# A change to a kernel

A Trainium2 kernel in Tile. Each change is traced through the code before it is run; then its result is given, and at the end why.

## The inputs

From the reference program:

~~~python
D_MODEL = 1024
BATCH = 1
SEQ = 1024
DEPTH = 2
N_META = 16
D_MIX = D_MODEL
ATTN_WIDTH = D_MIX // 2
CONV_CH = D_MIX - ATTN_WIDTH
N_ATTN_HEADS = 4
V_HEAD_DIM = ATTN_WIDTH // N_ATTN_HEADS
HEAD_DIM = V_HEAD_DIM // 2
QK_WIDTH = N_ATTN_HEADS * 2 * HEAD_DIM
IN_WIDTH = 2 * QK_WIDTH + ATTN_WIDTH + 2 * CONV_CH
CONV_WIDTH = 31
D_FF = -(-8 * D_MODEL // (3 * 256)) * 256
ROPE_THETA = 10000.0
Q_BLOCK = 128
NORM_EPS = 1e-5
kernel_name = "hybrid_diffattn_conformer_conv_swiglu"
_drawn_inputs = setup_inputs
def setup_inputs(seed: int = 0) -> dict:
    key = jax.random.key(seed)
    ks = jax.random.split(key, 20)
    f = jnp.float32
    nrm = lambda k, shape, s: jax.random.normal(k, shape, f) * s
    return {
        "x": nrm(ks[0], (BATCH, SEQ, D_MODEL), 1.0),
        "meta_tokens": nrm(ks[1], (N_META, D_MODEL), 1.0),
        "norm1_g": 1.0 + nrm(ks[2], (DEPTH, D_MODEL), 0.02),
        "w_in": nrm(ks[3], (DEPTH, D_MODEL, IN_WIDTH), D_MODEL ** -0.5),
        "b_glu": nrm(ks[4], (DEPTH, 2 * CONV_CH), 0.02),
        "conv_w": nrm(ks[5], (DEPTH, CONV_WIDTH, CONV_CH), CONV_WIDTH ** -0.5),
        "conv_b": nrm(ks[6], (DEPTH, CONV_CH), 0.02),
        "conv_ln_g": 1.0 + nrm(ks[7], (DEPTH, CONV_CH), 0.02),
        "conv_ln_b": nrm(ks[8], (DEPTH, CONV_CH), 0.02),
        "lam_q1": nrm(ks[9], (DEPTH, HEAD_DIM), 0.1),
        "lam_k1": nrm(ks[10], (DEPTH, HEAD_DIM), 0.1),
        "lam_q2": nrm(ks[11], (DEPTH, HEAD_DIM), 0.1),
        "lam_k2": nrm(ks[12], (DEPTH, HEAD_DIM), 0.1),
        "subln_g": 1.0 + nrm(ks[13], (DEPTH, V_HEAD_DIM), 0.02),
        "w_out": nrm(ks[14], (DEPTH, D_MIX, D_MODEL), D_MIX ** -0.5),
        "norm2_g": 1.0 + nrm(ks[15], (DEPTH, D_MODEL), 0.02),
        "w_gate_up": nrm(ks[16], (DEPTH, D_MODEL, 2 * D_FF), D_MODEL ** -0.5),
        "w_down": nrm(ks[17], (DEPTH, D_FF, D_MODEL), D_FF ** -0.5),
        "final_g": 1.0 + nrm(ks[18], (D_MODEL,), 0.02),
    }
def setup_inputs(seed=0):
    import zlib
    import numpy as np
    out = dict(_drawn_inputs(seed))
    spreads = {}
    factors = {'b_glu': 4.189,
     'conv_ln_g': 4.256,
     'conv_ln_b': 4.811,
     'lam_q1': 4.018,
     'subln_g': 3.867,
     'norm2_g': 3.143,
     'final_g': 2.916}
    for name, (base, spread) in spreads.items():
        noise = np.random.default_rng([zlib.crc32(name.encode()), seed]).standard_normal(out[name].shape)
        drawn = base * np.exp(spread * noise) if base else spread * noise
        out[name] = __import__('jax').numpy.asarray(drawn.astype(out[name].dtype))
    for name, factor in factors.items():
        out[name] = (out[name] * factor).astype(out[name].dtype)
    return out
~~~

## The kernel

This version passes the check below.

~~~python
import math
from contextlib import ExitStack
from itertools import chain
import numpy as np
import concourse.bass as bass
import concourse.tile as tile
from concourse import mybir
F32 = mybir.dt.float32
F32R = mybir.dt.float32r
BF16 = mybir.dt.bfloat16
AF = mybir.ActivationFunctionType
ALU = mybir.AluOpType
AX = mybir.AxisListType
P = 128
META = 16
L = 1040
D = 1024
KD = D // P
DEPTH = 2
NH = 4
HD = 64
CCH = 512
CW = 31
DFF = 2816
NF = DFF // P
EPS = 1e-5
GROUPS = ((3, 3, 3, 3, 3, 3, 4), (3, 3, 3, 3, 3, 3, 4))
NQ = 9
KCH = ((0, 400), (400, 912), (912, 1040))
CH0 = ((0, 272), (272, 656), (656, 1040))
CH1 = ((16, 528), (528, 1040))
HALVES = ((0, 528), (528, 1040))
CHF = ((16, 528), (528, 784), (784, 1040))
CHL = ((0, 352), (352, 696), (696, 1040))
SW = 1056
WB = 16
TW = 520
LA = 2
PRODS = ("a11", "s3", "s2", "s1", "a12", "a22", "s4")
OCN = (0, 4, 1, 5, 2, 6, 3, 7)
RA = 2.0
DVEJ = (0, 1)
BGSTEP = 2300.0
AHEAD = 1
CB = 2
SB = 15
PS_BUFS = {"pj": 3, "sc": 3, "tr": 2}
TB = 5
S8 = 8
NS = L // S8
PC = {}
def _cols():
    c = 0
    for l in range(DEPTH):
        for name, n in (("g1", 8), ("g2", 8), ("bglu", 8), ("cb", 4), ("lg", 4), ("lb", 4),
                        ("sub", 1), ("cw", 4 * CW)):
            PC[name, l] = c
            c += n
    PC["fg"] = c
    return c + 8
NPAR = _cols()
def key_chunks(n):
    m = -(-n // 512)
    b = [2 * (j * n // (2 * m)) for j in range(m)] + [n]
    return list(zip(b, b[1:]))
def tok(i):
    return (0, META) if i == 0 else (META + P * (i - 1), META + P * i)
def build(tc, xT, w_in, w_out, w_gu, w_down, params, lams, ctab, consts, tabs, outT):
    nc = tc.nc
    V, S, G, T_ = nc.vector, nc.scalar, nc.gpsimd, nc.tensor
    ctx = ExitStack()
    pool = lambda name, bufs, **kw: ctx.enter_context(tc.tile_pool(name=name, bufs=bufs, **kw))
    cp = pool("cp", 1)
    hp = pool("hp", 1)
    wp = pool("wp", 2)
    sp = pool("sp", 1)
    tp = pool("tp", 1)
    dp = pool("dp", 1, space=bass.MemoryType.DRAM)
    pp = pool("pp", 4, space=bass.MemoryType.PSUM)
    uid = [0]
    def nm(s):
        uid[0] += 1
        return f"{s}{uid[0]}"
    def big(dt=F32):
        return sp.tile([P, SW], dt, tag="S", name=nm("S"), bufs=SB)
    def pair(dt=F32):
        return sp.tile([P, 2, L], dt, tag="ST", name=nm("ST"), bufs=2)
    def ptile():
        return sp.tile([P, L + 4], F32, tag="p", name=nm("p"), bufs=4)
    def accs():
        a, b = pair(), pair()
        return [a[:, 0], a[:, 1], b[:, 0], b[:, 1]] + [ptile()[:, :L] for _ in range(4)]
    def tmp(dt=F32):
        return tp.tile([P, TW], dt, tag="T", name=nm("T"), bufs=TB)
    def slot(dt=F32):
        return wp.tile([P, 4 * P], dt, tag="w", name=nm("w"), bufs=WB)
    phase = []
    def open_phase(name):
        phase.append(ExitStack())
        phase.append(phase[0].enter_context(tc.tile_pool(name=name, bufs=1, reuse_waits="tile")))
    def close_phase():
        phase.pop()
        phase.pop().close()
    def small(n=NQ):
        return tp.tile([P, 16], F32, tag="small", name=nm("s"), bufs=16)
    def ps(tag):
        return pp.tile([P, 512], F32, tag=tag, name=nm(tag), bufs=PS_BUFS[tag])
    par = cp.tile([P, NPAR], F32, name="par")
    con = cp.tile([P, 2 * P + 16], F32, name="con")
    ones = cp.tile([P, P], F32, name="ones")
    onem = cp.tile([P, P], F32, name="onem")
    hh = [hp.tile([P, L], F32R, name=f"hh{k}") for k in range(KD)]
    hl = [hp.tile([P, L], F32R, name=f"hl{k}") for k in range(KD)]
    V.memset(ones, 1.0)
    V.memset(onem, 1.0 / CCH)
    def accum_sq(sqacc, first, src, c0, c1):
        if first:
            S.activation(sqacc[:, c0:c1], src, AF.Square)
        else:
            q = tmp()
            S.activation(q[:, :c1 - c0], src, AF.Square)
            V.tensor_tensor(sqacc[:, c0:c1], sqacc[:, c0:c1], q[:, :c1 - c0], op=ALU.add)
    ident = con[:, 0:P]
    mask = con[:, P:2 * P]
    m16 = con[:, 2 * P:2 * P + 16]
    nc.sync.dma_start(par, params)
    def col(name, l, i=0, n=1):
        c = PC[name, l] if l is not None else PC[name]
        return par[:, c + i:c + i + n]
    def rsqrt_cols(sq, n, blocks=range(NQ)):
        i0, i1 = blocks[0], blocks[-1] + 1
        pst = ps("sc")
        ms = small()
        V.memset(ms, 1.0)
        for i in blocks:
            a, b = tok(i)
            T_.matmul(pst[:b - a, i:i + 1], lhsT=sq[:, a:b], rhs=ones[:, 0:1], start=True, stop=True)
        f0 = max(i0, 1)
        V.tensor_scalar(ms[:, f0:i1], pst[:, f0:i1], 1.0 / n, EPS, op0=ALU.mult, op1=ALU.add)
        if i0 == 0:
            V.tensor_scalar(ms[:META, 0:1], pst[:META, 0:1], 1.0 / n, EPS, op0=ALU.mult, op1=ALU.add)
        rc = small()
        G.tensor_tensor(rc[:, i0:i1], ms[:, i0:i1], mhalf[:, i0:i1], op=ALU.pow)
        return rc
    def spread(rc, blocks=range(NQ), out=None):
        r = big() if out is None else out
        for k0, k1 in KCH:
            bl = [i for i in blocks if k0 <= tok(i)[0] < k1]
            if not bl:
                continue
            pb = ps("sc")
            dg = tmp()
            for i in bl:
                a, b = tok(i)
                n_ = b - a
                V.tensor_scalar(dg[:n_, a - k0:b - k0], ident[:n_, :n_], rc[:n_, i:i + 1], None, op0=ALU.mult)
                T_.matmul(pb[:, a - k0:b - k0], lhsT=ones[:n_, :], rhs=dg[:n_, a - k0:b - k0],
                          start=True, stop=True)
            lo, hi = tok(bl[0])[0], tok(bl[-1])[1]
            S.activation(r[:, lo:hi], pb[:, lo - k0:hi - k0], AF.Copy)
        return r
    mhalf = cp.tile([P, 16], F32, name="mhalf")
    S.activation(mhalf, ones[:, :16], AF.Copy, scale=-0.5)
    def wsplit(src, kn, scale=None, where=None):
        w = []
        for b0 in range(0, kn, 4):
            b1 = min(kn, b0 + 4)
            n = (b1 - b0) * P
            raw = slot()
            rw = raw[:, :n]
            nc.sync.dma_start(rw, src[:, b0:b1, :].rearrange("p k n -> p (k n)"))
            if where is None:
                hi, lo = slot(F32R)[:, :n], slot(F32R)[:, :n]
            else:
                hi, lo = where[:, b0 * P:b1 * P], where[:, (kn + b0) * P:(kn + b1) * P]
            if scale is None:
                S.activation(hi, rw, AF.Copy)
                V.tensor_tensor(lo, rw, hi.bitcast(F32), op=ALU.subtract)
            else:
                S.activation(hi, rw, AF.Copy, scale=scale)
                V.scalar_tensor_tensor(lo, rw, scale, hi.bitcast(F32), op0=ALU.mult, op1=ALU.subtract)
            w += [(hi[:, k * P:(k + 1) * P], lo[:, k * P:(k + 1) * P]) for k in range(b1 - b0)]
        return w
    plan, made = [], {}
    def make_plan(sub_ts):
        for l in range(DEPTH):
            for b in range(20):
                plan.append((("in", l, b), (w_in[l, b], KD), False))
            for n in range(KD):
                plan.append((("oa", l, n), (w_out[l, n, :, 0:4, :], 4, sub_ts[l]), False))
            for n in OCN:
                plan.append((("oc", l, n), (w_out[l, n, :, 4:8, :], 4), False))
            f0 = 0
            for gi, gn in enumerate(GROUPS[l]):
                for n in range(KD):
                    end = l == DEPTH - 1 and gi == len(GROUPS[l]) - 1
                    plan.append((("dn", l, gi, n), (w_down[l, n, :, f0:f0 + gn, :], gn), end and n >= 4))
                f0 += gn
    made_n = [0]
    def make(i):
        while made_n[0] <= i:
            k, args, own = plan[made_n[0]]
            made[k] = wsplit(*args, where=big(F32R) if own else None)
            made_n[0] += 1
    def fetch(*key):
        i = [p[0] for p in plan].index(key)
        make(i)
        j = i + AHEAD
        if j < len(plan) and not (plan[j][0][0] == "dn" and plan[j][0][3] == 0):
            make(j)
        return made.pop(key)
    def prefetch(*key):
        make([p[0] for p in plan].index(key))
    def mm3(out, w, xs, c0, c1):
        n = len(xs)
        for q, (wi, xi) in enumerate(((0, 0), (0, 1), (1, 0))):
            for k in range(n):
                T_.matmul(out, lhsT=w[k][wi], rhs=xs[k][xi][:, c0:c1],
                          start=(q == 0 and k == 0), stop=(q == 2 and k == n - 1))
    def mm3_some(out, w, xs, c0, c1, ks, first, last):
        for k in ks:
            for q, (wi, xi) in enumerate(((0, 0), (0, 1), (1, 0))):
                T_.matmul(out, lhsT=w[k][wi], rhs=xs[k][xi][:, c0:c1],
                          start=(first and q == 0 and k == ks[0]), stop=(last and q == 2 and k == ks[-1]))
    hs = list(zip(hh, hl))
    def split(hi, lo, src):
        S.activation(hi, src, AF.Copy)
        V.tensor_tensor(lo, src, hi.bitcast(F32), op=ALU.subtract)
    def gsplit(hi, lo, src, g):
        S.activation(hi, src, AF.Copy, scale=g)
        V.scalar_tensor_tensor(lo, src, g, hi.bitcast(F32), op0=ALU.mult, op1=ALU.subtract)
    def tt(o, a, b, op):
        V.tensor_tensor(o, a, b, op=op)
    bg, credit = [], [0.0]
    def tick(c):
        credit[0] += c
        while credit[0] >= BGSTEP:
            credit[0] -= BGSTEP
            if bg:
                bg.pop(0)()
    def flush():
        while bg:
            bg.pop(0)()
    def weave(main, filler, ratio):
        tm = tf = 0.0
        for c in main:
            tm += c
            tick(c)
            while tf < tm * ratio:
                x = next(filler, None)
                if x is None:
                    break
                tick(x)
                tf += x
    def drain(*gens):
        for g in gens:
            for c in g:
                tick(c)
    def drain_n(g, n):
        for _ in range(n):
            tick(next(g, 0.0))
    pads, turns = [], [0, 0]
    def make_pads():
        pads[:] = [[phase[1].tile([P, P], F32, tag=f"pad{i}{j}", name=nm("pad")) for j in range(2)]
                   for i in range(2)]
        for t in pads[0] + pads[1]:
            G.memset(t, 0.0)
    def padded(which):
        turns[which] += 1
        return pads[which][turns[which] % 2]
    def project_qk(l, h, cosr, sinr, st, pre=None):
        if pre is None:
            wa = fetch("in", l, 3 * h)
            wb = fetch("in", l, 3 * h + 1)
        else:
            done = []
            for c0, c1 in CH0:
                done.append((ps("pj"), ps("tr")))
            lag = 2
            steps = [(i, k + lag * i) for i in range(2) for k in range(KD)]
            for i, k in sorted(steps, key=lambda t: (t[1], t[0])):
                k -= lag * i
                for q, (x, y) in enumerate(((0, 0), (0, 1), (1, 0))):
                    if True:
                        for c, (c0, c1) in enumerate(CH0):
                            T_.matmul(done[c][i][:, :c1 - c0], lhsT=pre[i][k][x],
                                      rhs=hs[k][y][:, c0:c1], start=(k == 0 and q == 0),
                                      stop=(k == KD - 1 and q == 2))
        st += [pair(F32R) for _ in range(2)]
        if pre is not None:
            ab = [big(), big()]
            for c, (c0, c1) in enumerate(CH0):
                for i in range(2):
                    S.activation(ab[i][:, c0:c1], done[c][i][:, :c1 - c0], AF.Copy)
        for c, (c0, c1) in enumerate(CH0):
            n = c1 - c0
            if pre is None:
                pa, pb = ps("pj"), ps("pj" if h else "tr")
                mm3(pa[:, :n], wa, hs, c0, c1)
            else:
                pa, pb = ab[0][:, c0:c1], ab[1][:, c0:c1]
            t = [tmp() for _ in range(4)]
            tt(t[0][:, :n], pa[:, :n], cosr[:, c0:c1], ALU.mult)
            tt(t[1][:, :n], pa[:, :n], sinr[:, c0:c1], ALU.mult)
            yield 10 * n
            if pre is None:
                mm3(pb[:, :n], wb, hs, c0, c1)
            tt(t[2][:, :n], pb[:, :n], sinr[:, c0:c1], ALU.mult)
            tt(t[3][:, :n], pb[:, :n], cosr[:, c0:c1], ALU.mult)
            tt(t[0][:, :n], t[0][:, :n], t[2][:, :n], ALU.subtract)
            tt(t[1][:, :n], t[1][:, :n], t[3][:, :n], ALU.add)
            for x in range(2):
                split(st[0][:, x, c0:c1], st[1][:, x, c0:c1], t[x][:, :n])
            yield 10 * n
    def make_stacks(st):
        stacks = []
        for c in range(2):
            q = slice(32 * c, 32 * c + 32)
            k = slice(64 + 32 * c, 96 + 32 * c)
            three = []
            for parts in (((0, q), (1, q)), ((0, k), (0, k)), ((1, k), (1, k))):
                s = big(F32R)
                for j, (x, rows) in enumerate(parts):
                    nc.sync.dma_start(s[64 * j:64 * j + 64, :L].bitcast(F32), st[x][rows].bitcast(F32))
                three.append(s)
            stacks.append(three)
        return stacks
    def project_v(l, h, rcol, out):
        wv = fetch("in", l, 3 * h + 2)
        v0 = padded(0)
        vv = big()
        out += [v0, vv]
        def turn(vT, c0, c1):
            s0 = max(c0, META)
            if c0 == 0:
                px = ps("tr")
                T_.transpose(px[:META, :P], vT[:, 0:META], ident)
                S.activation(v0[:META, :], px[:META, :P], AF.Copy, scale=rcol[:META, 0:1])
            px = ps("tr")
            for a in range(s0, c1, P):
                T_.transpose(px[:, a - s0:a - s0 + P], vT[:, a - c0:a - c0 + P], ident)
            for a in range(s0, c1, P):
                i = 1 + (a - META) // P
                S.activation(vv[:, a - META:a - META + P], px[:, a - s0:a - s0 + P], AF.Copy,
                             scale=rcol[:, i:i + 1])
        prev = None
        for c0, c1 in CH0:
            pv = ps("pj")
            mm3(pv[:, :c1 - c0], wv, hs, c0, c1)
            vT = tmp()
            S.activation(vT[:, :c1 - c0], pv[:, :c1 - c0], AF.Copy)
            if prev:
                turn(*prev)
            prev = (vT, c0, c1)
            yield 10 * (c1 - c0) + 300
        turn(*prev)
    def attention(l, h, stacks, v0, vv, nlam, cats, fin):
        q0 = 1 if l == DEPTH - 1 else 0
        oall = big()
        o0 = phase[1].tile([META, P], F32, tag="o0", name=nm("o0"), bufs=2)
        ss = small()
        zz = [small(), small()]
        V.memset(ss, 1.0)
        V.memset(zz[0], 1.0)
        def scores(i):
            qa, qb = tok(i)
            sz = qb - qa
            p = []
            for c in range(2):
                qs, kk, kl = stacks[c]
                pt = ptile()
                nch = 0
                for k0, k1 in key_chunks(qb):
                    n = k1 - k0
                    pc = ps("sc")
                    T_.matmul(pc[:sz, :n], lhsT=qs[:, qa:qb], rhs=kk[:, k0:k1], start=True, stop=False)
                    T_.matmul(pc[:sz, :n], lhsT=qs[:, qa:qb], rhs=kl[:, k0:k1], start=False, stop=True)
                    e = min(k1, qa)
                    if e > k0:
                        V.tensor_scalar(pt[:sz, k0:e], pc[:sz, :e - k0], 1.0, None, op0=ALU.mult, op1=ALU.max,
                                        accum_out=pt[:sz, qb + nch:qb + nch + 1])
                        nch += 1
                V.tensor_tensor(pt[:sz, qa:qb], pc[:sz, qa - k0:n], mask[:sz, :sz], op=ALU.add)
                nmx = small()
                V.tensor_reduce(nmx[:sz, 0:1], pt[:sz, qa:qb + nch], op=ALU.max, axis=AX.X, negate=True)
                S.activation(pt[:sz, :qb], pt[:sz, :qb], AF.Exp, bias=nmx[:sz, 0:1], accum_out=zz[c][:sz, i:i + 1])
                p.append(pt)
            z = small()
            V.reciprocal(z[:sz, 0:1], zz[1][:sz, i:i + 1])
            V.tensor_scalar(z[:sz, 4:5], z[:sz, 0:1], zz[0][:sz, i:i + 1], nlam[:sz], op0=ALU.mult, op1=ALU.mult)
            V.scalar_tensor_tensor(p[0][:sz, :qb], p[1][:sz, :qb], z[:sz, 4:5], p[0][:sz, :qb],
                                   op0=ALU.mult, op1=ALU.add)
            return p[0]
        def turn(i, a):
            qa, qb = tok(i)
            sz = qb - qa
            blocks = []
            gs = [(1, min(4, i + 1))] + [(g, min(g + 4, i + 1)) for g in range(4, i + 1, 4)]
            for g, ge in gs:
                ptg = ps("tr")
                if g == 1:
                    T_.transpose(ptg[:META, 384:384 + sz], a[:sz, 0:META], ident[:sz, :sz])
                    aT0 = padded(1)
                    S.activation(aT0[:META, :sz], ptg[:META, 384:384 + sz], AF.Copy)
                    blocks.append((aT0[:, :sz], v0))
                    if ge <= g:
                        continue
                aT = phase[1].tile([P, 512], F32, tag="aT", name=nm("aT"), bufs=3)
                for j in range(g, ge):
                    ka, kb = tok(j)
                    T_.transpose(ptg[:, (j - g) * P:(j - g + 1) * P], a[:sz, ka:kb], ident[:sz, :sz])
                S.activation(aT[:, :(ge - g) * P], ptg[:, :(ge - g) * P], AF.Copy)
                for j in range(g, ge):
                    blocks.append((aT[:, (j - g) * P:(j - g + 1) * P], vv[:, (j - 1) * P:j * P]))
            return blocks
        def values(i, blocks):
            qa, qb = tok(i)
            sz = qb - qa
            po = ps("tr")
            for j, (lh, rh) in enumerate(blocks):
                T_.matmul(po[:sz, :P], lhsT=lh, rhs=rh, start=(j == 0), stop=(j == len(blocks) - 1))
            dst = o0[:, :] if i == 0 else oall[:, (i - 1) * P:i * P]
            S.activation(dst, po[:sz, :P], AF.Copy)
            S.activation(po[:sz, :P], po[:sz, :P], AF.Square, accum_out=ss[:sz, i:i + 1])
        prev = None
        for i in range(q0, NQ):
            if prev is not None:
                blocks = turn(*prev)
                yield 107 * prev[0] + 107
            a = scores(i)
            yield 4 * tok(i)[1] / 2.4 + 100
            if prev is not None:
                values(prev[0], blocks)
                yield 220 * prev[0] + 220
            prev = (i, a)
        blocks = turn(*prev)
        yield 107 * NQ
        values(prev[0], blocks)
        yield 220 * NQ
        fin.append((q0, ss, zz[0], o0, oall, cats))
    def finalize(q0, ss, z0, o0, oall, cats):
        r0 = small()
        V.reciprocal(r0[:, :NQ], z0[:, :NQ])
        cat = big()
        cats.append(cat)
        f = small()
        tt(f[:, :NQ], r0[:, :NQ], r0[:, :NQ], ALU.mult)
        tt(f[:, :NQ], f[:, :NQ], ss[:, :NQ], ALU.mult)
        V.tensor_scalar(f[:, :NQ], f[:, :NQ], 1.0 / P, EPS, op0=ALU.mult, op1=ALU.add)
        f2 = small()
        G.tensor_tensor(f2[:, :NQ], f[:, :NQ], mhalf[:, :NQ], op=ALU.pow)
        tt(f2[:, :NQ], f2[:, :NQ], r0[:, :NQ], ALU.mult)
        for k0, k1 in KCH:
            pc = ps("tr")
            s0 = k0
            for i in range(q0, NQ):
                a, b = tok(i)
                if a < k0 or a >= k1:
                    continue
                n = b - a
                if i == q0:
                    s0 = a
                src = o0[:, :] if i == 0 else oall[:, (i - 1) * P:i * P]
                V.tensor_scalar(src, src, f2[:n, i:i + 1], None, op0=ALU.mult)
                T_.transpose(pc[:, a - k0:b - k0], src, ident[:n, :n])
            S.activation(cat[:, s0:k1], pc[:, s0 - k0:k1 - k0], AF.Copy)
    def glu(l, j, rs, out):
        z = big()
        ct = None
        if j not in DVEJ:
            ct = phase[1].tile([P, 320], F32, tag="ct", name=nm("ct"), bufs=2)
            nc.sync.dma_start(ct, ctab[l, j])
        out.append((z, ct))
        if j in DVEJ:
            ph = lambda c0, c1: z[:, c0:c1].rearrange("p (n s) -> p n s", s=S8)
        else:
            ph = lambda c0, c1: z[:, :L].rearrange("p (s n) -> p n s", s=S8)[:, c0 // S8:c1 // S8, :]
        ns = lambda t, n: t[:, :n].rearrange("p (n s) -> p n s", s=S8)
        w = fetch("in", l, 12 + 2 * j)
        for c0, c1 in CH0:
            n = c1 - c0
            pa = ps("pj")
            mm3(pa[:, :n], w, hs, c0, c1)
            tt(ph(c0, c1), ns(pa, n), ns(rs[:, c0:c1], n), ALU.mult)
            yield 10 * n
        w = fetch("in", l, 13 + 2 * j)
        for c0, c1 in CH0:
            n = c1 - c0
            pg = ps("pj")
            mm3(pg[:, :n], w, hs, c0, c1)
            t = tmp()
            tt(t[:, :n], pg[:, :n], rs[:, c0:c1], ALU.mult)
            S.activation(t[:, :n], t[:, :n], AF.Sigmoid, bias=col("bglu", l, 4 + j))
            V.scalar_tensor_tensor(ph(c0, c1), ph(c0, c1), col("bglu", l, j), ns(t, n),
                                   op0=ALU.add, op1=ALU.mult)
            yield 10 * n
    def conv_dve(l, j, z, out):
        y = big()
        cw = lambda o: col("cw", l, (CW - 1 - o) * 4 + j)
        bg.append(lambda: V.tensor_scalar(y[:, :L], z[:, :L], cw(0), col("cb", l, j), op0=ALU.mult, op1=ALU.add))
        for o in range(1, CW):
            bg.append(lambda o=o: V.scalar_tensor_tensor(y[:, o:L], z[:, :L - o], cw(o), y[:, o:L],
                                                         op0=ALU.mult, op1=ALU.add))
        bg.append(lambda: S.activation(z[:, :L].rearrange("p (s n) -> p n s", s=S8),
                                       y[:, :L].rearrange("p (n s) -> p n s", s=S8), AF.Copy))
        out[j] = z
    def conv(l, j, z, ct, out):
        xf = big()
        xv = xf.rearrange("p (g n) -> p g n", g=8)
        V.memset(xv[:, :, 0:2], 0.0)
        for g in range(8):
            nc.sync.dma_start(xv[:, g, 2:2 + NS],
                              z[16 * g:16 * g + 16, :L].rearrange("c (s n) -> c s n", s=S8))
        y = big()
        out[j] = y
        py = None
        for g in range(8):
            w = phase[1].tile([P, 5 * P], F32, tag="cw", name=nm("cw"), bufs=CB)
            wv = w[:, :].rearrange("p (d c r) -> p d c r", d=5, c=16)
            a = ct[:, 40 * g:40 * g + 40].rearrange("p (d r) -> p d r", d=5)
            (G if l == 0 and j == 1 else V).tensor_tensor(wv, a.unsqueeze(2).broadcast_to([P, 5, 16, S8]),
                            m16.unsqueeze(1).unsqueeze(3).broadcast_to([P, 5, 16, S8]), op=ALU.mult)
            if g % 3 == 0:
                py = ps("sc")
            o = (g % 3) * NS
            for d in range(5):
                a = 0 if d <= 2 else 2
                T_.matmul(py[:, o + a:o + NS], lhsT=w[:, d * P:(d + 1) * P],
                          rhs=xv[:, g, 2 + a - d:2 + NS - d], start=(d == 0), stop=(d == 4))
            yield 1085
            if g % 3 == 2 or g == 7:
                g0 = g - g % 3
                ysb = tmp()
                S.activation(ysb[:, :o + NS], py[:, :o + NS], AF.Copy)
                for gg in range(g0, g + 1):
                    nc.sync.dma_start(y[16 * gg:16 * gg + 16, :L].rearrange("c (r n) -> c r n", r=S8),
                                      ysb[:, (gg - g0) * NS:(gg - g0 + 1) * NS])
        S.activation(y[:, :L], y[:, :L], AF.Identity, bias=col("cb", l, j))
        yield 0
    def conv_norm(l, ys, cats):
        sq = big()
        for c0, c1 in CHL:
            n = c1 - c0
            pm = ps("sc")
            for j in range(4):
                T_.matmul(pm[:, :n], lhsT=onem, rhs=ys[j][:, c0:c1], start=(j == 0), stop=(j == 3))
            for j in range(4):
                tt(ys[j][:, c0:c1], ys[j][:, c0:c1], pm[:, :n], ALU.subtract)
                accum_sq(sq, j == 0, ys[j][:, c0:c1], c0, c1)
            yield 2400
        rc = rsqrt_cols(sq, CCH)
        yield 3000
        r = spread(rc)
        yield 1500
        for j in range(4):
            tt(ys[j][:, :L], ys[j][:, :L], r[:, :L], ALU.mult)
            c = big()
            S.activation(c[:, :L].rearrange("p (n s) -> p s n", s=S8),
                         ys[j][:, :L].rearrange("p (s n) -> p s n", s=S8), AF.Silu,
                         scale=col("lg", l, j), bias=col("lb", l, j))
            ys[j] = c
            yield 2000
        for j in range(4):
            hi, lo = big(F32R), big(F32R)
            split(hi[:, :L], lo[:, :L], ys[j][:, :L])
            cats.append((hi, lo))
        yield 0
    nlams, subs = [], []
    def small_params(l):
        lam_init = 0.8 - 0.6 * math.exp(-0.3 * l)
        lt = tmp()
        nc.sync.dma_start(lt[:, :4 * HD], lams[l])
        lq = lt[:, :4 * HD].rearrange("p (a b d) -> p a b d", a=2, b=2)
        le = small()
        tt(lq[:, :, 0, :], lq[:, :, 0, :], lq[:, :, 1, :], ALU.mult)
        V.tensor_reduce(le[:, 0:2], lq[:, :, 0, :], op=ALU.add, axis=AX.X)
        S.activation(le[:, 2:4], le[:, 0:2], AF.Exp)
        nlam_t = nlams[l]
        V.scalar_tensor_tensor(nlam_t, le[:, 3:4], -lam_init, le[:, 2:3], op0=ALU.add, op1=ALU.subtract)
        sub_t = subs[l]
        V.tensor_scalar(sub_t, col("sub", l), 1.0 - lam_init, None, op0=ALU.mult)
    xraw = big()
    nc.sync.dma_start(xraw[:, :L], xT[0])
    for l in range(DEPTH):
        nlams.append(cp.tile([P, 1], F32, name=nm("nlam")))
        subs.append(cp.tile([P, 1], F32, name=nm("subs")))
    make_plan(subs)
    for l in range(DEPTH):
        open_phase(f"mix{l}")
        make_pads()
        last = l == DEPTH - 1
        chunks = CH1 if last else CH0
        if l == 0:
            hsrc = [xT[n] for n in range(KD)]
            hsave = [dp.tile([P, L], F32, name=f"hs{n}") for n in range(KD)]
        else:
            hsrc = hsave
        pre = None
        if l == 0:
            raws = []
            pre = []
            sqacc = big()
            for k in range(KD):
                if k in (0, 2):
                    pre.append(fetch("in", 0, k // 2))
                raw = big() if k else xraw
                raws.append(raw)
                if k:
                    nc.sync.dma_start(raw[:, :L], xT[k])
                gsplit(hh[k], hl[k], raw[:, :L], col("g1", 0, k))
                for c0, c1 in HALVES:
                    t = raw[:, c0:c1]
                    S.activation(sqacc[:, c0:c1] if k == 0 else t, t, AF.Square)
                    if k:
                        tt(sqacc[:, c0:c1], sqacc[:, c0:c1], t, ALU.add)
            nc.sync.dma_start(con, consts)
        rcol = rsqrt_cols(sqacc, D)
        rs = spread(rcol)
        cosr, sinr = big(), big()
        for t, i in ((cosr, 0), (sinr, 1)):
            nc.sync.dma_start(t[:, :L], tabs[i])
        for c0, c1 in CH0:
            for t in (cosr, sinr):
                tt(t[:, c0:c1], t[:, c0:c1], rs[:, c0:c1], ALU.mult)
        acats, ccats, ys, zs = [], [], [None] * 4, []
        def wout_attn(n):
            w = fetch("oa", l, n)
            t = acc[n]
            for c0, c1 in chunks:
                po = ps("pj")
                mm3(po[:, :c1 - c0], w, acats, c0, c1)
                tt(t[:, c0:c1], po[:, :c1 - c0], t[:, c0:c1], ALU.add)
                yield 5 * (c1 - c0)
        def glus(js):
            for j in js:
                yield from glu(l, j, rs, zs)
                if j in DVEJ:
                    conv_dve(l, j, zs[j][0], ys)
        st, vs = [], []
        drain(project_qk(l, 0, cosr, sinr, st, pre))
        if l == 0:
            for i in range(DEPTH):
                small_params(i)
        cats, fin = [], []
        for h in range(NH):
            stacks = make_stacks(st)
            vs = []
            drain(project_v(l, h, rcol, vs))
            if fin:
                finalize(*fin.pop())
            st = []
            if h + 2 == NH:
                fill, ratio = chain(project_qk(l, h + 1, cosr, sinr, st), glus((0,))), RA
            elif h + 1 < NH:
                fill, ratio = project_qk(l, h + 1, cosr, sinr, st), 1.3
            else:
                fill, ratio = glus((1, 2)), 1.8
            weave(attention(l, h, stacks, *vs, nlams[l], cats, fin), fill, ratio)
            drain(fill)
        fill = glus((3,))
        drain_n(fill, 2)
        finalize(*fin.pop())
        weave(conv(l, 2, *zs[2], ys), fill, 2.4)
        drain(fill)
        for cat in cats:
            hi, lo = big(F32R), big(F32R)
            a = chunks[0][0]
            split(hi[:, a:L], lo[:, a:L], cat[:, a:L])
            acats.append((hi, lo))
        acc = accs()
        for n in range(KD):
            nc.sync.dma_start(acc[n][:, chunks[0][0]:], hsrc[n][:, chunks[0][0]:])
        fill = chain(wout_attn(0), wout_attn(1))
        weave(conv(l, 3, *zs[3], ys), fill, 1.6)
        drain(fill)
        flush()
        fill = chain(*[wout_attn(n) for n in range(2, KD)])
        weave(conv_norm(l, ys, ccats), fill, 1.0)
        drain(fill)
        t0 = chunks[0][0]
        H = (L - t0) // 2
        half = ((t0, t0 + H), (t0 + H, L))
        sub = ((0, H),) if H <= 512 else ((0, H // 2), (H // 2, H))
        sqacc = big()
        homes = hh + hl
        xc = {q: [None] * 4 for q in PRODS}
        def forms(k):
            (a0, a1), (b0, b1) = half
            x, y = acc[k], acc[k + 4]
            g, e = col("g2", l, k), col("g2", l, k + 4)
            stt = lambda o, a, sc, b, op: V.scalar_tensor_tensor(o, a, sc, b, op0=ALU.mult, op1=op)
            src = {"a11": (x[:, a0:a1], g), "a12": (y[:, a0:a1], e)}
            def new(q, sc=None):
                t = tmp()[:, :H]
                src[q] = (t, sc)
                return t
            def hi(q):
                t = homes.pop(0) if homes else big(F32R)
                xc[q][k] = (t[:, 0:H], t[:, TW:TW + H])
                a, sc = src[q]
                S.activation(xc[q][k][0], a, AF.Copy, **({} if sc is None else {"scale": sc}))
            def lo(q):
                h, t = xc[q][k]
                a, sc = src[q]
                if sc is None:
                    tt(t, a, h.bitcast(F32), ALU.subtract)
                else:
                    stt(t, a, sc, h.bitcast(F32), ALU.subtract)
            hi("a11")
            d = new("s1", g)
            tt(d, x[:, b0:b1], x[:, a0:a1], ALU.subtract)
            hi("s1")
            lo("a11")
            yield
            lo("s1")
            yield "second"
            s4 = new("s4")
            S.activation(s4, y[:, b0:b1], AF.Copy, scale=e)
            s3 = new("s3")
            stt(s3, x[:, b0:b1], g, s4, ALU.subtract)
            hi("s3")
            s2 = new("s2")
            stt(s2, d, g, s4, ALU.subtract)
            hi("s2")
            lo("s3")
            yield
            hi("a12")
            s1 = new("a22")
            stt(s1, y[:, a0:a1], e, s2, ALU.add)
            lo("s2")
            yield
            hi("a22")
            hi("s4")
            lo("a12")
            yield
            lo("a22")
            lo("s4")
            yield
        def squares(n):
            for c0, c1 in half:
                accum_sq(sqacc, n == 0, acc[n][:, c0:c1], c0, c1)
                yield
        raws, made7 = {}, {}
        def load7(j):
            raws[j] = []
            for t, h in ((0, 0), (1, 0), (1, 1), (0, 1)):
                r = slot()
                nc.sync.dma_start(r, w_gu[l, j, t, :, 4 * h:4 * h + 4, :].rearrange("p k n -> p (k n)"))
                raws[j].append(r)
        def hilo(j, q, src):
            hi, lo = slot(F32R), slot(F32R)
            split(hi, lo, src)
            made7[j, q] = (hi, lo)
        def prep(j, q):
            if j not in raws:
                load7(j)
            r = raws[j]
            g1, u1, u2, g2 = r[:4]
            if q == "a11":
                hilo(j, q, g1)
            elif q == "s3":
                x = slot()
                tt(x, u1, g1, ALU.subtract)
                hilo(j, q, x)
            elif q == "s2":
                x, y = slot(), slot()
                tt(x, u1, u2, ALU.add)
                tt(y, g1, x, ALU.subtract)
                r += [x, y]
                hilo(j, q, y)
            elif q == "a12":
                hilo(j, q, g2)
            elif q == "s1":
                hilo(j, q, r[4])
            elif q == "a22":
                hilo(j, q, u2)
            else:
                x = slot()
                tt(x, g2, r[5], ALU.add)
                hilo(j, q, x)
                del raws[j]
        steps = [(j, q) for j in range(NF) for q in PRODS]
        nprep = [0]
        def ahead(i):
            while nprep[0] < min(len(steps), i + 1):
                j, q = steps[nprep[0]]
                prep(j, q)
                if q == "s1" and j + 1 < NF:
                    load7(j + 1)
                nprep[0] += 1
        def product(outs, j, q, first):
            w = made7.pop((j, q))
            for c, (s0, s1) in enumerate(sub):
                for p, (wi, xi) in enumerate(((0, 0), (0, 1), (1, 0))):
                    for k in range(4):
                        T_.matmul(outs[c][:, :s1 - s0], lhsT=w[wi][:, k * P:(k + 1) * P],
                                  rhs=xc[q][k][xi][:, s0:s1], start=(first and p == 0 and k == 0),
                                  stop=(p == 2 and k == 3), skip_group_check=True)
        todo, first, second = [], [], []
        def some(n, form=True):
            while n and (todo or (form and (first or second))):
                q = (second or first or todo) if form else todo
                x = next(q[0], 0)
                if x == 0:
                    q.pop(0)
                    continue
                if x == "second":
                    halves.append(q.pop(0))
                n -= 1
        halves = []
        no = 0
        for i, n in enumerate(OCN):
            w = fetch("oc", l, n)
            t = acc[n]
            for c0, c1 in chunks:
                po = ps(("pj", "tr")[no % 2])
                no += 1
                mm3(po[:, :c1 - c0], w, ccats, c0, c1)
                tt(t[:, c0:c1], po[:, :c1 - c0], t[:, c0:c1], ALU.add)
                some(1)
            if i == 4:
                ahead(1)
            if i % 2:
                while not halves:
                    some(1)
                second.append(halves.pop())
                todo += [squares(n - 4), squares(n)]
            else:
                first.append(forms(n))
        while second:
            some(1)
        ahead(2)
        close_phase()
        open_phase(f"ffn{l}")
        sb = [ps("sc") for _ in sub]
        for c, (s0, s1) in enumerate(sub):
            T_.matmul(sb[c][:, :s1 - s0], lhsT=xc["a11"][0][0][:, :P], rhs=xc["a11"][0][0][:, s0:s1],
                      start=True, stop=True)
        jobs, later, sq = [], [], [None]
        nd = [0]
        def down(gi, f0, gn, mids):
            end = gi == len(GROUPS[l]) - 1
            ws = {}
            if end:
                sq[0] = big()
            if end and last:
                order = [(n, [c]) for c in CHF for n in range(KD)]
                rf = big()
            else:
                order = [(n, chunks) for n in range(KD)]
            def settle(n, c0, c1, po):
                t = acc[n]
                tt(t[:, c0:c1], po[:, :c1 - c0], t[:, c0:c1], ALU.add)
                if end:
                    if not last:
                        gsplit(hh[n][:, c0:c1], hl[n][:, c0:c1], t[:, c0:c1], col("g1", l + 1, n))
                    accum_sq(sq[0], n == 0, t[:, c0:c1], c0, c1)
            outs = [(n, c) for n, cs in order for c in cs]
            owed = []
            def close(c):
                c0, c1 = c
                bl = range(1 + (c0 - META) // P, 1 + (c1 - META) // P)
                spread(rsqrt_cols(sq[0], D, bl), bl, rf)
                for m in range(KD):
                    t = acc[m]
                    V.scalar_tensor_tensor(t[:, c0:c1], t[:, c0:c1], col("fg", None, m), rf[:, c0:c1],
                                           op0=ALU.mult, op1=ALU.mult)
                    nc.sync.dma_start(outT[m, :, c0 - META:c1 - META], t[:, c0:c1])
            early = 4 if end else 0
            pos = []
            for n, (c0, c1) in outs[:early]:
                if n not in ws:
                    ws[n] = fetch("dn", l, gi, n)
                po = ps(("pj", "tr")[len(pos) % 2])
                pos.append(po)
                mm3_some(po[:, :c1 - c0], ws[n], mids, c0, c1, range(gn - 1), True, False)
            for (n, (c0, c1)), po in zip(outs, pos):
                mm3_some(po[:, :c1 - c0], ws[n], mids, c0, c1, [gn - 1], False, True)
                settle(n, c0, c1, po)
            for i, (n, (c0, c1)) in enumerate(outs):
                if i >= early:
                    if n not in ws:
                        ws[n] = fetch("dn", l, gi, n)
                    po = ps(("pj", "sc")[nd[0] % 2])
                    nd[0] += 1
                    mm3(po[:, :c1 - c0], ws[n], mids, c0, c1)
                    settle(n, c0, c1, po)
                if end and not last and c1 == L:
                    nc.sync.dma_start(hsave[n], acc[n])
                if end and last:
                    if owed and n == 2:
                        close(owed.pop())
                    if n == KD - 1:
                        owed.append((c0, c1))
            for c in owed:
                close(c)
        f0 = gi = 0
        mids = []
        i = 0
        for j in range(NF):
            gn = GROUPS[l][gi]
            m = len(mids)
            mh, ml = (big(F32R), big(F32R)) if m == 0 else (None, None) if m == 3 else [
                phase[1].tile([P, L], F32R, tag="m", name=nm("m"), bufs=4) for _ in range(2)]
            for q in PRODS:
                ahead(i + LA)
                if q == "a11":
                    sa = [ps("pj") for _ in sub]
                    product(sa, j, q, True)
                    for c, (s0, s1) in enumerate(sub):
                        S.activation(sb[c][:, :s1 - s0], sa[c][:, :s1 - s0], AF.Copy)
                elif q == "s3":
                    sd = [ps("tr") for _ in sub]
                    product(sd, j, q, True)
                    v1 = tmp()
                    for c, (s0, s1) in enumerate(sub):
                        S.activation(v1[:, s0:s1], sd[c][:, :s1 - s0], AF.Copy)
                elif q == "s2":
                    product(sb, j, q, False)
                    v0 = tmp()
                    for c, (s0, s1) in enumerate(sub):
                        S.activation(v0[:, s0:s1], sb[c][:, :s1 - s0], AF.Copy)
                elif q == "a12":
                    product(sa, j, q, False)
                    if j == 0:
                        rs = spread(rc, range(1 if last else 0, NQ))
                    z0 = tmp()[:, :H]
                    for c, (s0, s1) in enumerate(sub):
                        tt(z0[:, s0:s1], sa[c][:, :s1 - s0], rs[:, half[0][0] + s0:half[0][0] + s1], ALU.mult)
                    S.activation(z0, z0, AF.Silu)
                elif q == "s1":
                    product(sb, j, q, False)
                    for c, (s0, s1) in enumerate(sub):
                        tt(v1[:, s0:s1], sb[c][:, :s1 - s0], v1[:, s0:s1], ALU.add)
                elif q == "a22":
                    product(sd, j, q, False)
                    tt(z0, z0, rs[:, half[0][0]:half[0][1]], ALU.mult)
                    for c, (s0, s1) in enumerate(sub):
                        tt(v0[:, s0:s1], sd[c][:, :s1 - s0], v0[:, s0:s1], ALU.add)
                    tt(z0, z0, v0[:, :H], ALU.mult)
                else:
                    product(sb, j, q, False)
                    z1 = tmp()[:, :H]
                    for c, (s0, s1) in enumerate(sub):
                        tt(z1[:, s0:s1], sb[c][:, :s1 - s0], rs[:, half[1][0] + s0:half[1][0] + s1], ALU.mult)
                    S.activation(z1, z1, AF.Silu)
                    if m == 3:
                        mh, ml = big(F32R), big(F32R)
                    split(mh[:, half[0][0]:half[0][1]], ml[:, half[0][0]:half[0][1]], z0)
                if q == "a11":
                    for f in later:
                        f()
                    later.clear()
                    if jobs:
                        prefetch("dn", l, jobs[0][0], 0)
                if j == 0:
                    some(6)
                    if q == "s1":
                        some(99)
                        rc = rsqrt_cols(sqacc, D, range(1 if last else 0, NQ))
                if j == NF - 1 and q == "s1":
                    prefetch("dn", l, len(GROUPS[l]) - 1, 0)
                if q == "s3":
                    for job in jobs:
                        down(*job)
                    jobs.clear()
                i += 1
            def finish(z1=z1, v1=v1, mh=mh, ml=ml):
                h0, h1 = half[1]
                tt(z1, z1, rs[:, h0:h1], ALU.mult)
                tt(z1, z1, v1[:, :H], ALU.mult)
                split(mh[:, h0:h1], ml[:, h0:h1], z1)
            later.append(finish)
            mids.append((mh, ml))
            if len(mids) == gn:
                jobs.append((gi, f0, gn, mids))
                f0 += gn
                gi += 1
                mids = []
        for f in later:
            f()
        for job in jobs:
            down(*job)
        sqacc = sq[0]
        close_phase()
    ctx.close()
def _layout(i):
    f = np.float32
    c = np.ascontiguousarray
    a = {k: np.asarray(v) for k, v in i.items()}
    x = np.concatenate([a["meta_tokens"], a["x"][0]], axis=0)
    out = {"xT": c(x.T.reshape(KD, P, L))}
    blk = lambda w: w.reshape(w.shape[0], -1, P, w.shape[2])
    wi = a["w_in"]
    cols = []
    for h in range(NH):
        for half in range(2):
            for base in (0, 512):
                for cc in range(2):
                    s = base + (h * 2 + cc) * HD + 32 * half
                    cols.append(np.arange(s, s + 32))
        cols.append(np.arange(1024 + h * P, 1024 + (h + 1) * P))
    for j in range(4):
        cols.append(np.arange(1536 + j * P, 1536 + (j + 1) * P))
        cols.append(np.arange(2048 + j * P, 2048 + (j + 1) * P))
    wi = wi[:, :, np.concatenate(cols)]
    nb = lambda w: c(blk(w).reshape(DEPTH, -1, P, w.shape[2] // P, P).transpose(0, 3, 2, 1, 4))
    out["w_in"] = nb(wi)
    out["w_out"] = nb(a["w_out"])
    gu = nb(a["w_gate_up"])
    out["w_gu"] = c(gu.reshape(DEPTH, 2, NF, P, KD, P).transpose(0, 2, 1, 3, 4, 5))
    out["w_down"] = nb(a["w_down"])
    par = np.zeros((P, NPAR), f)
    put = lambda name, l, v: par.__setitem__((slice(None), slice(PC[name, l], PC[name, l] + v.shape[1])), v)
    pk = lambda v: v.reshape(-1, P).T
    lams = []
    for l in range(DEPTH):
        put("g1", l, pk(a["norm1_g"][l]))
        put("g2", l, pk(a["norm2_g"][l]))
        put("bglu", l, pk(a["b_glu"][l]))
        put("cb", l, pk(a["conv_b"][l]))
        put("lg", l, pk(a["conv_ln_g"][l]))
        put("lb", l, pk(a["conv_ln_b"][l]))
        put("sub", l, pk(a["subln_g"][l]))
        put("cw", l, pk(a["conv_w"][l].reshape(-1)))
        lam = np.concatenate([a["lam_q1"][l], a["lam_k1"][l], a["lam_q2"][l], a["lam_k2"][l]])
        lams.append(np.broadcast_to(lam, (P, 4 * HD)))
    par[:, PC["fg"]:PC["fg"] + 8] = pk(a["final_g"])
    out["params"] = par
    out["lams"] = c(np.stack(lams))
    ct = np.zeros((DEPTH, 4, 16, S8, 8, 5, S8), f)
    cw = a["conv_w"].reshape(DEPTH, CW, 4, 8, 16)
    for s in range(S8):
        for d in range(5):
            for r in range(S8):
                off = S8 * d + r - s
                if 0 <= off < CW:
                    ct[:, :, :, s, :, d, r] = cw[:, CW - 1 - off].transpose(0, 1, 3, 2)
    out["ctab"] = ct.reshape(DEPTH, 4, P, 320)
    con = np.zeros((P, 2 * P + 16), f)
    con[:, :P] = np.eye(P, dtype=f)
    con[:, P:2 * P] = np.where(np.arange(P)[None, :] <= np.arange(P)[:, None], 0.0, -1e30)
    con[np.arange(P), 2 * P + np.arange(P) // S8] = 1.0
    out["consts"] = con
    pos = np.arange(L, dtype=f)
    inv = (10000.0 ** (-np.arange(0, HD, 2, dtype=f) / f(HD))).astype(f)
    ang = (pos[None, :] * inv[:, None]).astype(f)
    tab = np.stack([np.cos(ang.astype(np.float64)), np.sin(ang.astype(np.float64))])
    tab = np.tile(tab, (1, 4, 1))
    tab[:, :64] *= HD ** -0.5
    out["tabs"] = tab.astype(f)
    return out
_ORDER = ("xT", "w_in", "w_out", "w_gu", "w_down", "params", "lams", "ctab", "consts", "tabs")
def kernel(**inputs):
    import concourse.bacc as _bacc
    from concourse.bass_utils import run_bass_kernel_spmd as _run
    lay = _layout(inputs)
    nc = _bacc.Bacc("TRN2", target_bir_lowering=False, num_devices=1, dynamic_dma_scratch_size=1024)
    arrays, args = {}, []
    for name in _ORDER:
        arr = np.ascontiguousarray(lay[name])
        arrays[f"in_{name}"] = arr
        args.append(nc.dram_tensor(f"in_{name}", arr.shape, mybir.dt.from_np(arr.dtype), kind="ExternalInput").ap())
    args.append(nc.dram_tensor("out_T", (KD, P, L - META), F32, kind="ExternalOutput").ap())
    with tile.TileContext(nc) as tc:
        build(tc, *args)
    r = _run(nc, [arrays], core_ids=[0])
    got = np.asarray(r.results[0]["out_T"])
    return np.ascontiguousarray(got.reshape(D, L - META).T)[None]
~~~

## The check

Each version is built for the chip and then run in the instruction-level simulator with its race detector on. The run must end, and the outputs must be finite and agree with the reference within bounds. A version can fail by a data race, a semaphore race, a deadlock, NaN or inf, wrong values, a read of memory that it has not written, or a refusal by the build. The simulator fills memory that was never written with NaN and refuses most reads of bytes that still belong to an earlier tile. Tile gives a tile its slot at its first write; tiles of one tag take their slots in the order in which the code first writes them, while other ready work may be reordered; a deadlock over slots is found when the kernel is built.

## Change 1, to the kernel above

~~~diff
--- before.py
+++ after.py
@@ -186,9 +186,12 @@
         for l in range(DEPTH):
             for b in range(20):
                 plan.append((("in", l, b), (w_in[l, b], KD), False))
-            for n in range(KD):
-                plan.append((("oa", l, n), (w_out[l, n, :, 0:4, :], 4, sub_ts[l]), False))
+            oa = lambda n: plan.append((("oa", l, n), (w_out[l, n, :, 0:4, :], 4, sub_ts[l]), False))
+            for n in range(KD - 1):
+                oa(n)
             for n in OCN:
+                if n == KD - 1:
+                    oa(n)
                 plan.append((("oc", l, n), (w_out[l, n, :, 4:8, :], 4), False))
             f0 = 0
             for gi, gn in enumerate(GROUPS[l]):
@@ -623,11 +626,13 @@
             for t in (cosr, sinr):
                 tt(t[:, c0:c1], t[:, c0:c1], rs[:, c0:c1], ALU.mult)
         acats, ccats, ys, zs = [], [], [None] * 4, []
+        no = [0]
         def wout_attn(n):
             w = fetch("oa", l, n)
             t = acc[n]
             for c0, c1 in chunks:
-                po = ps("pj")
+                po = ps(("pj", "tr")[no[0] % 2])
+                no[0] += 1
                 mm3(po[:, :c1 - c0], w, acats, c0, c1)
                 tt(t[:, c0:c1], po[:, :c1 - c0], t[:, c0:c1], ALU.add)
                 yield 5 * (c1 - c0)
@@ -674,7 +679,7 @@
         weave(conv(l, 3, *zs[3], ys), fill, 1.6)
         drain(fill)
         flush()
-        fill = chain(*[wout_attn(n) for n in range(2, KD)])
+        fill = chain(*[wout_attn(n) for n in range(2, KD - 1)])
         weave(conv_norm(l, ys, ccats), fill, 1.0)
         drain(fill)
         t0 = chunks[0][0]
@@ -808,16 +813,35 @@
                     halves.append(q.pop(0))
                 n -= 1
         halves = []
-        no = 0
+        row = lambda: ps(("pj", "tr")[no[0] % 2])
+        outs = [(n, c0, c1) for n in OCN for c0, c1 in chunks]
+        ws, open_ = {}, []
+        def rows_of(n):
+            if n not in ws:
+                if n == KD - 1:
+                    ws[n] = fetch("oa", l, n) + fetch("oc", l, n)
+                else:
+                    ws[n] = fetch("oc", l, n)
+            return ws[n]
+        for n, c0, c1 in outs[:4]:
+            open_.append(row())
+            no[0] += 1
+        for k in range(4):
+            for po, (n, c0, c1) in zip(open_, outs):
+                mm3_some(po[:, :c1 - c0], rows_of(n), ccats, c0, c1, [k], k == 0, k == 3)
         for i, n in enumerate(OCN):
-            w = fetch("oc", l, n)
+            w = rows_of(n)
             t = acc[n]
             for c0, c1 in chunks:
-                po = ps(("pj", "tr")[no % 2])
-                no += 1
-                mm3(po[:, :c1 - c0], w, ccats, c0, c1)
+                if open_:
+                    po = open_.pop(0)
+                else:
+                    po = row()
+                    no[0] += 1
+                    mm3(po[:, :c1 - c0], w, ccats if n < KD - 1 else acats + ccats, c0, c1)
                 tt(t[:, c0:c1], po[:, :c1 - c0], t[:, c0:c1], ALU.add)
                 some(1)
+            del ws[n]
             if i == 4:
                 ahead(1)
             if i % 2:
~~~

### Trace

Step 1, hunks in order.
- `make_plan`: `oa` entries 0 to 6 stay ahead of the `oc` entries; `oa` 7 moves to just before `oc` 7. Tag "w", 16 slots.
- `no = [0]` per layer; `wout_attn` alternates its PSUM tile between "pj" (3 bufs) and "tr" (2 bufs).
- The fill woven with `conv_norm` runs `wout_attn` for n = 2..6 only.
- The `OCN` loop: four groups opened early by `mm3_some` over `ccats`; row 7 becomes one group over `acats + ccats`, with weights `fetch("oa", l, 7) + fetch("oc", l, 7)`; `del ws[n]` ends each row. This touches tags "pj", "tr", "w", and the tiles behind `acats` and `ccats` (tag "S", `SB = 15`).

Step 2, the plan. `oa = lambda n: plan.append(... w_out[l, n, :, 0:4, :] ...)` reads `l` when called, and it is called inside the same trip of `l`, so the layer is right. `OCN = (0, 4, 1, 5, 2, 6, 3, 7)` gives oa0..oa6, oc0, oc4, oc1, oc5, oc2, oc6, oc3, oa7, oc7. `fetch` of oa6 makes oc0 one ahead; `fetch` of oc3 makes oa7; `fetch` of oa7 makes oc7; `fetch` of oc7 finds ("dn", l, 0, 0) next and skips it. Every key is popped once. The scale `sub_ts[l]` still goes with oa7. The order matches use.

Step 3, the PSUM tags. Is "tr" free while `wout_attn` uses it? `conv` and `conv_norm` take "sc" only, and `finalize`, which takes "tr", comes earlier in the code. Each `wout_attn` tile is read by its `tt` right after its matmuls. The early groups take four tiles strictly alternating, thus two "pj" and two "tr", within 3 and 2. Each sits in its own tile and so its own bank, which keeps one group's `start` from clearing another's written-bits (the Trainium skill's PSUM page says `first_mm` clears the whole bank over its quadrants). Nothing between the opening and the first `tt` asks for another PSUM tile. The tags hold.

Step 4, the early groups' arithmetic. Layer 0, `chunks = CH0`: `outs[:4]` is (0, 0..272), (0, 272..656), (0, 656..1040), (4, 0..272). For k = 0, `first` is True and `q == 0 and k == ks[0]` starts the group; k = 1, 2 neither start nor stop; k = 3 stops at q = 2. `zip(open_, outs)` pairs the four correctly. In the main loop n = 0 pops three, n = 4 pops one and then computes its other two chunks by `mm3`. Layer 1, `CH1`: rows 0 and 4 pop two each. Rows 0 and 4 have `oc` weights only, which is right because their attention part was already added by `wout_attn`. Widest chunk is 512, one bank. The values hold.

Step 5, row 7's arithmetic. `w` has 4 + 4 pairs; `acats + ccats` has 4 + 4 pairs. `mm3` walks n = 8, starts at q = 0, k = 0, and stops at q = 2, k = 7. `acc[7]` still holds only the residual from `hsrc`, since `wout_attn(7)` is gone, and the `tt` adds both parts once. On paper the number is right.

Step 6, "w" slots. After the early groups oc0, oc4 and oc1 are held: 6 slots plus a passing raw. `ahead(1)` at i == 4 holds four raws and four product halves. At row 7: 8 + 2 (oa7) + 2 (oc7) = 12, with at most a raw and the previous row's pair beside it: 15 of 16. This fits.

Step 7, lifetimes in tag "S". Row 7 is where `acats` is now last read: `mm3(po[:, :c1 - c0], w, ccats if n < KD - 1 else acats + ccats, c0, c1)`. How many "S" slots must then be live together? `acats` is built by `for cat in cats: hi, lo = big(F32R), big(F32R)`; there are NH = 4 heads, one `cat` each from `finalize`, so 8 tiles. `ccats` is built at the end of `conv_norm` by `for j in range(4): hi, lo = big(F32R), big(F32R)`, so 8 more. `big` is `sp.tile([P, SW], dt, tag="S", ..., bufs=SB)`, with `SB = 15`. The sum is 16 against 15 slots, with `ys[3]`, source of the last split, not even counted.

Step 8, can the overlap be escaped by reordering or an earlier release? Before the change the last reader of `acats` was `wout_attn(7)`, whose matmuls read only `acats`, the oa weights and a "pj" tile. They needed nothing of `ccats`, so `acats` slots could come free while the first writes of the `ccats` tiles waited, even where the code placed those matmuls later.

After the change, a slot of any `acats` tile is released only after row 7's group has read it. The first pass, q = 0, runs k = 0..7 and thus reads `ccats[0..3][0]`. The q = 1 pass reads each activation's low half, `acats[k][1]`, then `ccats[k][1]`. The q = 2 pass starts with `acats[0][0]` again and comes after all `ccats` low halves were read. So the `acats` high halves need the complete `ccats` first.

The low halves `acats[0..3][1]` are last read in q = 1 at k = 0..3, before `ccats[*][1]` in that pass. Does that let the last `ccats` low tile take one of their slots? No, because rows 0..6 come earlier on the same TensorE queue and "pj"/"tr" tiles are taken in code order. Row 0's early group already reads `ccats[3][1]` at k = 3, q = 1 by `mm3_some(... [k], k == 0, k == 3)`, and row 7's `po` follows it in tag order. Row 7 also waits for its "tr" or "pj" slot to come free from those earlier rows, which cannot finish without `ccats[3][1]`.

Step 9, the cycle written out. The split `hi, lo` for j = 3 in `conv_norm` needs the 7th and 8th `ccats` slots. With 8 held by `acats` and 7 by earlier `ccats` tiles, all 15 are in use once everything else has been freed. The first write of `ccats[3][1]` waits for an `acats` or `ccats` release. `ccats` tiles are read by every row to row 7, so they cannot be released. `acats` tiles wait for row 7. Row 7 waits for rows 0..6 through PSUM tiles, and these wait for `ccats[3][1]`. In practice `ys[3]` keeps one more slot, since that split's `V.tensor_tensor(lo, src, ...)` reads it, so the stop already comes at `ccats[3][0]`. In this code no other buffer serves: `homes = hh + hl` is used only for `xc`, and `sqacc = big()` comes later in the same tag. The cycle occurs in layer 0 and does not depend on timing.

Step 10, remaining places. The new names `row`, `outs`, `ws`, `open_` and `rows_of` do not collide with those inside `down`, which are its own locals. The old integer `no` has no reader left. Nothing there fails earlier.

Step 11, weighing. The arithmetic, plan order, PSUM tags and weight slots all hold. The extended life of `acats` across the creation of `ccats` asks for 16 slots, 17 with `ys[3]`, from a tag of 15, and each possible release leads back to the blocked write. The forecast is a slot deadlock found when the kernel is built.

Verdict before the run: it deadlocks (chance of passing: 3 in 100).

### Result

The version deadlocked.

~~~text
DeadlockException: Deadlock detected!
Tile S965_4936 (needed by I-4938, InstTensorTensor from kernel.py::231) is waiting for a slot of tag 'S' of pool 'sp' (bufs=15); all of that tag's slots are held by S867_4393, S868_4394, S869_4397, S870_4398, S871_4401, S872_4402, S873_4405, S874_4406, S956_4894, S958_4911, S960_4927, S961_4928, S962_4931, S963_4932, S964_4935.
Tile tr986_5065 (needed by I-5066, InstMatmult from kernel.py::221) is waiting for a slot of tag 'tr' of pool 'pp' (bufs=2); all of that tag's slots are held by tr975_4992, tr977_4994.
Tile pj995_5123 (needed by I-5124, InstMatmult from kernel.py::221) is waiting for a slot of tag 'pj' of pool 'pp' (bufs=3); all of that tag's slots are held by pj976_4993, pj978_4995, pj987_5080.
Tile w1019_5286 (needed by I-5288, InstActivation from kernel.py::230) is waiting for a slot of tag 'w' of pool 'wp' (bufs=16); all of that tag's slots are held by w1000_5161, w1006_5216, w1007_5217, w1015_5278, w1016_5280, w1017_5282, w1018_5284, w969_4945, w970_4946, w980_4998, w981_4999, w983_5013, w984_5014, w989_5096, w990_5097, w999_5160.
If the tiles on a line above must be live at the same time, raise bufs= for their tag or give some of them another tag.
  line 1089, in kernel: with tile.TileContext(nc) as tc:
~~~

## Trying a fix

Steps 7 to 9 found it. S867 to S874 are `acats`, S956 and S958 are `ys[2]` and `ys[3]`, S960 to S964 are five `ccats` tiles; S965 is `ccats[2][1]`, earlier than step 9 places the stop. Row 7's attention products must precede every product that needs `ccats`.

~~~diff
--- before.py
+++ after.py
@@ -188,9 +188,7 @@
                 plan.append((("in", l, b), (w_in[l, b], KD), False))
             oa = lambda n: plan.append((("oa", l, n), (w_out[l, n, :, 0:4, :], 4, sub_ts[l]), False))
-            for n in range(KD - 1):
+            for n in range(KD):
                 oa(n)
-            for n in OCN:
-                if n == KD - 1:
-                    oa(n)
+            for n in OCN[-1:] + OCN[:-1]:
                 plan.append((("oc", l, n), (w_out[l, n, :, 4:8, :], 4), False))
             f0 = 0
@@ -819,9 +817,17 @@
         def rows_of(n):
             if n not in ws:
-                if n == KD - 1:
-                    ws[n] = fetch("oa", l, n) + fetch("oc", l, n)
-                else:
-                    ws[n] = fetch("oc", l, n)
+                ws[n] = fetch("oc", l, n)
             return ws[n]
+        w7 = fetch("oa", l, KD - 1) + fetch("oc", l, KD - 1)
+        open7 = []
+        for c in chunks:
+            open7.append(row())
+            no[0] += 1
+        for k in range(8):
+            for po, (c0, c1) in zip(open7, chunks):
+                mm3_some(po[:, :c1 - c0], w7, acats + ccats, c0, c1, [k], k == 0, k == 7)
+        for po, (c0, c1) in zip(open7, chunks):
+            t = acc[KD - 1]
+            tt(t[:, c0:c1], po[:, :c1 - c0], t[:, c0:c1], ALU.add)
         for n, c0, c1 in outs[:4]:
             open_.append(row())
@@ -831,7 +837,10 @@
                 mm3_some(po[:, :c1 - c0], rows_of(n), ccats, c0, c1, [k], k == 0, k == 3)
         for i, n in enumerate(OCN):
-            w = rows_of(n)
+            w = rows_of(n) if n < KD - 1 else None
             t = acc[n]
             for c0, c1 in chunks:
+                if w is None:
+                    some(1)
+                    continue
                 if open_:
                     po = open_.pop(0)
@@ -839,8 +848,8 @@
                     po = row()
                     no[0] += 1
-                    mm3(po[:, :c1 - c0], w, ccats if n < KD - 1 else acats + ccats, c0, c1)
+                    mm3(po[:, :c1 - c0], w, ccats, c0, c1)
                 tt(t[:, c0:c1], po[:, :c1 - c0], t[:, c0:c1], ALU.add)
                 some(1)
-            del ws[n]
+            ws.pop(n, None)
             if i == 4:
                 ahead(1)
~~~

Row 7 stays one group per chunk, but k = 0..3 of all chunks need only `acats`, so those eight slots come free before the last `ccats` tiles are needed. At most three PSUM tiles stay open, within three "pj" and two "tr"; the four early groups wait only for row 7's adds. The plan follows the new order. The remaining risk is slot pressure in "w" or "S" that the first deadlock hid. Chance of passing: 87 in 100.

The patched version passed the check.

The run confirms the reordered group; it was not run on a chip. The patch cures the fault but gives up row 7's products in the last `OCN` turn. "must precede" is too strong: by then `hh` and `hl` are idle and could hold tiles. "At most three PSUM tiles stay open" fits row 7; the early groups open four. "wait only for row 7's adds" omits `ccats` and weights, and the two early groups in "pj" find free slots without those adds. No hunk was tested alone.

## Why change 1 failed

The rule, given under "The check", is that a tile gets its slot at its first write, and tiles of one tag are first written in code order. A slot comes back only after its tile's last use, so a reader that needs the waiting tile, directly or through something else it waits for, cannot free one for it.

In the passing kernel `wout_attn(7)` read `acats` without needing `ccats`, so those slots came free.

On a chip. The build stops while the instructions are being ordered, so no program exists and nothing reaches a chip.

The trace in hindsight. The forecast was right. Steps 7 and 8 decided it. Step 9 miscounts in two places. "8 held by `acats` and 7 by earlier `ccats` tiles" should be 8, 5 and two `ys` tiles. "the stop already comes at `ccats[3][0]`" should be `ccats[2][1]`; step 9 counted `ys[3]` but missed `ys[2]`, the source of that split. Step 8 also gives the order on the TensorE queue as a reason; ready work may still be reordered while the program is being built, so of the two orders it names it is that of the PSUM tiles that holds row 7 back. Step 6's 15 of 16 is a count for running rows; of the message's 16 held "w" tiles twelve are the weights of six stalled rows and four are the raw tiles that `ahead(1)` loads. The layer, which step 9 puts at 0, is not printed.

To carry over. When a change moves the last read of a group of tiles past the first writes of another group in the same tag, add both groups and the sources still being read, then check whether the late reader needs the tiles that wait, directly or through something else it waits for.
